# A change to a kernel

A Trainium2 kernel in raw Bass. Each change is traced through the code before it is run; then its result is given, and at the end why.

## The inputs

From the reference program:

~~~python
D_MODEL = 2048
BATCH = 1
SEQ = 256
DEPTH = 1
DEC_BATCH = 8
DEC_SEQ = 4
PAST_LEN = 256
PAGE_SIZE = 128
A_WIDTH = D_MODEL
A_GROUPS = 8
A_GROUP_DIM = A_WIDTH // A_GROUPS
CHUNK = 128
N_HEADS = 16
KV_HEADS = 4
HEAD_DIM = 128
Q_PER_KV = N_HEADS // KV_HEADS
ROPE_DIM = HEAD_DIM // 4
ROPE_THETA = 500000.0
CMP_BLOCK = 32
SLC_BLOCK = 64
CMP_PER_SLC = SLC_BLOCK // CMP_BLOCK
N_SELECT = 8
WINDOW = 512
Q_BLOCK = 128
SCALE = HEAD_DIM ** -0.5
N_GROUPS = 4
EXPERTS_PER_GROUP = 8
N_EXPERTS = N_GROUPS * EXPERTS_PER_GROUP
TOP_K_IN_GROUP = 2
EXPERT_DIM = 256
EPS = 1e-6
NEG = -1e30
FORCE_BONUS = 1e4
Q_COLS = N_HEADS * HEAD_DIM
KV_COLS = KV_HEADS * HEAD_DIM
IN_COLS = 2 * A_WIDTH + Q_COLS + 6 * KV_COLS + 3 * N_HEADS + 2 * D_MODEL
kernel_name = 'hybrid_gmlp_nsa_hmoe_step'
~~~

The reference program's inputs, by name, type and shape:

~~~text
x_prompt: float32 [1, 256, 2048]
x_sample: float32 [8, 4, 2048]
cache_k_cmp: float32 [1, 20, 128, 4, 128]
cache_v_cmp: float32 [1, 20, 128, 4, 128]
cache_k_slc: float32 [1, 20, 128, 4, 128]
cache_v_slc: float32 [1, 20, 128, 4, 128]
state_k_win: float32 [1, 8, 256, 4, 128]
state_v_win: float32 [1, 8, 256, 4, 128]
page_table: int32 [8, 2]
g_mix: float32 [1, 2048]
w_in: float32 [1, 2048, 13360]
a_ln_g: float32 [1, 2048]
a_ln_b: float32 [1, 2048]
a_w_s: float32 [1, 8, 128, 128]
a_b_s: float32 [1, 8, 128]
cmp_pe_k: float32 [1, 32, 128]
cmp_w1_k: float32 [1, 32, 128, 128]
cmp_w2_k: float32 [1, 128, 128]
cmp_pe_v: float32 [1, 32, 128]
cmp_w1_v: float32 [1, 32, 128, 128]
cmp_w2_v: float32 [1, 128, 128]
w_pa: float32 [1, 2048, 2048]
w_pb: float32 [1, 2048, 2048]
w_o: float32 [1, 2048, 2048]
g_ffn: float32 [1, 2048]
w_rg: float32 [1, 2048, 4]
b_rg: float32 [1, 4]
w_re: float32 [1, 2048, 32]
b_re: float32 [1, 32]
w_gate: float32 [1, 32, 2048, 256]
w_up: float32 [1, 32, 2048, 256]
w_down: float32 [1, 32, 256, 2048]
g_final: float32 [2048]
~~~

## The kernel

This version passes the check below. Parts that the changes do not touch are left out, as marked.

~~~python
from contextlib import ExitStack
import numpy as np
import concourse.bass as bass
from concourse import mybir
F32 = mybir.dt.float32
F32R = mybir.dt.float32r
I32 = mybir.dt.int32
U32 = mybir.dt.uint32
ALU = mybir.AluOpType
ACT = mybir.ActivationFunctionType
AX_X = mybir.AxisListType.X
ds = bass.ds
P = 128
D = 2048
KT = D // P
SEQ, DB, DT = 256, 8, 4
NS = DB * DT
TOK = SEQ + NS
ROWS = (P, P, NS)
NH, KVH, GQ, HD = 16, 4, 4, 128
RD, HALF = 32, 16
PAST = 256
PAGES = DB * PAST // P
CB = 32
NSEQ = DB + 1
NCB = PAST // CB
SCALE = float(HD) ** -0.5
EPS = 1e-6
NEG = -1e30
AG = 8
NG, EPG = 4, 8
NE = NG * EPG
ED = 256
CAP = 64
MAXCH = -(-TOK // CAP)
NOVF = 2 * TOK // CAP
NITEM = NE + NOVF
NOWHERE = 1 << 20
# ... lines 39 to 50 left out
def constants():
    f = np.float32
    c = np.zeros((P, CW), f)
    def put(name, a):
        o, w = CONSTS[name]
        a = np.asarray(a, f).reshape(a.shape[0], -1)
        c[:a.shape[0], o:o + w] = a
    r = np.arange(P)
    put("ident", np.eye(P))
    put("before", (r[:, None] < r[None, :]))
# ... lines 61 to 67 stand in the diff
    row_t = np.arange(NH * DT) % DT
    k = np.arange(NS)
    put("smask", np.where((k // DT)[None, None] == np.arange(DB)[None, :, None],
                          np.where((k % DT)[None, None] <= row_t[:, None, None], 0, NEG), NEG))
# ... lines 72 to 84 left out
    put("iota32", np.tile(np.arange(NE), (P, 1)))
    put("base32", np.tile(np.arange(NE) * CAP, (P, 1)))
    put("iota8", np.tile(np.arange(8), (P, 1)))
    put("ovf_no", np.tile(np.repeat(np.arange(NOVF), NE), (P, 1)))
# ... lines 89 to 92 left out
def bcast(ap, shape):
    return ap.broadcast_to(shape)
class Chain:
    def __init__(self, eng, sem):
        self.eng, self.sem, self.n, self.lead = eng, sem, 0, None
    def value(self):
        return self.n if self.lead is None else self.lead + self.n
    def link(self, ins):
        ins.then_inc(self.sem, 1)
        self.n += 1
        self.eng.wait_ge(self.sem, self.value())
def apart(eng, sem, value, passed):
    if not (isinstance(value, int) and value <= 0):
        eng.wait_ge(sem, value)
        eng.sem_inc(passed, 1)
def loop(eng, chain, count, body, last=False):
    start = chain.n if chain else 0
    body(0)
    if chain:
        per = chain.n - start
        chain.n = start
    with eng.Fori(1, count - last) as i:
        if chain and per:
            chain.lead = i * per
        body(i)
    if chain:
        assert chain.n == start + per
        chain.lead = None
        chain.n = start + per * (count - last)
    if last:
        body(count - 1)
def after(eng, sem, value):
    if not (isinstance(value, int) and value <= 0):
        eng.wait_ge(sem, value)
# ... lines 127 to 129 left out
def build(nc, a, outs, cap_debug=None):
    (y_prompt, y_sample, o_kcp, o_vcp, o_ksp, o_vsp, o_kwp, o_vwp,
     o_kcs, o_vcs, o_kss, o_vss, o_kws, o_vws, o_vchunk) = outs
    with ExitStack() as ctx:
        def sb(name, shape, dt=F32):
            return ctx.enter_context(nc.sbuf_tensor(name, shape, dt))
# ... lines 136 to 139 left out
        slot_d = nc.dram_tensor("slot_d", (NITEM * CAP, 2), I32, kind="Internal").ap()
# ... lines 141 to 151 left out
        qT = mem[:, Q0:Q0 + KT * TOK].rearrange("p (k t) -> p k t", k=KT)
        v_tok = mem[:, U0:U0 + 3 * D].rearrange("p (t c) -> p t c", t=3)
        uT = mem[:, U0 + 3 * D:K0].rearrange("p (k t) -> p k t", k=KT)
        kv = mem[:, K0:W0].rearrange("p (t c) -> p t c", t=3)
# ... lines 156 to 159 left out
        vx = mem[:, U0 + 4096:U0 + 8192].rearrange("p (b t c) -> p b t c", b=2, t=4)
# ... lines 161 to 189 left out
        kT = sb("kT", [P, 2, KVH, TOK])
        hidcT = sb("hidcT", [P, 2, NSEQ * KVH * NCB])
        kcT = sb("kcT", [P, NSEQ * KVH * NCB])
# ... lines 193 to 196 left out
        gbr = sb("gbr", [P, 3, NH, 3])
        gsm = sb("gsm", [NH * DT, DB, 3])
        att = xt[:].rearrange("p t d -> p (t d)")
        page_rows = att[:, 0:1024].rearrange("p (b c) -> p b c", b=2)
        rtmp = att[:, 1024:1024 + 48 * HALF].rearrange("p (k c) -> p k c", k=4)
# ... lines 202 to 210 stand in the diff
        hidc_st = att[:, 5472:5472 + KVH * NCB]
# ... lines 212 to 218 stand in the diff
        hid = kT[:].rearrange("p b h t -> p (b h t)")[0:CAP, KT * CAP + ED:KT * CAP + 2 * ED]
        hidT = sb("hidT", [P, 2, 2 * CAP + P - CAP], F32R)
        sig = kT[:].rearrange("p b h t -> p (b h t)")[:, 0:4 * TOK].rearrange("p (a c t) -> p a c t", a=2, c=2)
        wbr = att[:, 4096:4096 + KT * 48].rearrange("p (k c) -> p k c", k=KT)
        wr = sb("wr", [P, KT, NG + NE])
        rb = sb("rb", [P, NG + NE])
        lg = sb("lg", [P, 3, NG + NE])
        g8 = sb("g8", [P, 3, 8])
        mx8 = sb("mx8", [P, 3, 8])
# ... lines 228 to 242 stand in the diff
        ovf_cmp = kT[:].rearrange("p b h t -> p (b h t)")[:, 0:NOVF * NE].rearrange("p (o e) -> p o e", o=NOVF)
# ... lines 244 to 250 stand in the diff
            o, w = CONSTS[name]
# ... lines 252 to 257 stand in the diff
                  "stores_a stores_g stores_s "
                  "w_in0 w_in1 w_in2 w_in3 w_used "
                  "act_chain dve_chain pe_passed dve_passed pool_passed sp_passed "
                  "squares rstd_sq normed tp_full tp_free "
# ... lines 262 to 268 stand in the diff
                  "ids_ready slots_rdy xg_in xt_done xgh_done xgT_ready hg_done hid_done ht_done hidTh_done hidT_ready "
                  "y_act y_dve y_out piece_in0 piece_in1 piece_in2 piece_in3 piece_in4 piece_in5 hi_done lo_done piece_used "
                  "idx_ready out_idx_ready g_ffn_in o_idx o_xg o_w o_xt o_xgh o_xgT o_hg o_hid o_ht o_hidTh o_hidT o_hi o_lo o_used o_ya o_free o_yout "
                  "x2_done fin_sq fin_ready init_done dve_init kxT_full").split():
# ... lines 273 to 291 left out
        def _(sp):
            def load_x():
                for t in range(2):
                    sp.dma_start(xt[:, t, :], a["x_prompt"][0, t * P:(t + 1) * P, :]).then_inc(s.x_in, 16)
                sp.dma_start(xt[0:NS, 2, :], a["x_sample"].rearrange("b t d -> (b t) d")).then_inc(s.x_in, 16)
            load_x()
            def load(it, u, src, col):
# ... lines 299 to 301 left out
                sp.dma_start(ring[:, u], src[:, 8 * h:8 * h + 8, ds(col, 256)]).then_inc(w_sems[u], 16)
            def stream(first, count, src, col0):
                def body(it):
                    for u in range(4):
                        load(it, u, src, (it - first) * 512 + (col0 + 256 * (u // 2)))
# ... lines 307 to 328 left out
            def load_piece(e, q, done):
                if q < 4:
                    st = staging[q].rearrange("p (k c) -> p k c", k=4)
# ... lines 332 to 341 left out
            def experts(j):
                for b in range(2):
                    e = j * 2 + b
                    for q in range(6):
                        last = isinstance(e, int) and e == NE - 1
# ... lines 347 to 369 left out
            for t in range(3):
                sp.wait_ge(s.fin_ready, t + 1)
                dst = y_prompt[0, t * P:(t + 1) * P, :] if t < 2 else y_sample.rearrange("b t d -> (b t) d")
                sp.dma_start(dst, fin[t][0:ROWS[t]]).then_inc(s.stores_s, 16)
            sp.wait_ge(s.stores_s, 48)
            sp.wait_ge(s.stores_a, 16 * N_STORES_A)
# ... lines 376 to 385 stand in the diff
            pool.wait_ge(s.normed, 3)
            for n, cache in enumerate(("cache_k_cmp", "cache_v_cmp")):
                rows = a[cache].rearrange("l n t h d -> t (l n) (h d)")
# ... lines 389 to 401 left out
            def sequences(i):
                for b in range(2):
                    apart(pool, s.kxT_full, i * 8 + 4 * (b - 1), s.pool_passed)
                    apart(pool, s.tpv_done, i * 2 + (b - 1), s.pool_passed)
                    for u in range(2):
                        page = pool.value_load(ptab[0:1, ds(i * 4 + (2 * b + u), 1)], min_val=0, max_val=a["cache_k_slc"].shape[1] - 1)
                        pool.dma_start(kx[:, b, u], ks[:, ds(page, 1)].rearrange("p a c -> p (a c)")).then_inc(kvx_sems[b], 16)
                        pool.dma_start(vx[:, b, u], vs[:, ds(page, 1)].rearrange("p a c -> p (a c)")).then_inc(kvx_sems[b], 16)
                    pool.dma_start(kx[:, b, 2:4], kw[:, ds(i * 2 + b, 1)].rearrange("p a u c -> p (a u) c")).then_inc(kvx_sems[b], 16)
                    pool.dma_start(vx[:, b, 2:4], vw[:, ds(i * 2 + b, 1)].rearrange("p a u c -> p (a u) c")).then_inc(kvx_sems[b], 16)
            loop(pool, None, DB // 2, sequences)
            pool.wait_ge(s.tpv_done, DB)
# ... lines 414 to 417 left out
            for b in range(DB):
                r = slice(DT * b, DT * b + DT)
                pool.dma_start(wss_raw[r, :, r], a["a_w_s"][0, :, 0:DT, 0:DT].rearrange("g i j -> i g j")).then_inc(s.ws_in, 16)
            for t in range(2):
                pool.dma_start(sbias[:, :, t * P:(t + 1) * P], a["a_b_s"][0].partition_broadcast(P)).then_inc(s.ln_in, 16)
            for b in range(DB):
                pool.dma_start(sbias[:, :, SEQ + DT * b:SEQ + DT * b + DT], a["a_b_s"][0, :, 0:DT].partition_broadcast(P)).then_inc(s.ln_in, 16)
            pool.dma_start(ln_g, a["a_ln_g"][0].partition_broadcast(P)).then_inc(s.ln_in, 16)
            pool.dma_start(ln_b, a["a_ln_b"][0].partition_broadcast(P)).then_inc(s.ln_in, 16)
            pool.wait_ge(s.ws_in, 16 * (1 + DB))
            nc.gpsimd.affine_select(out=ws_raw, in_=ws_raw, compare_op=ALU.is_ge, fill=0.0, base=0,
                                    pattern=[[0, AG], [-1, P]], channel_multiplier=1).then_inc(s.ws_masked, 1)
            nc.gpsimd.affine_select(out=wss_raw, in_=wss_raw, compare_op=ALU.is_ge, fill=0.0, base=0,
                                    pattern=[[0, AG], [-1, NS]], channel_multiplier=1).then_inc(s.ws_masked, 1)
# ... lines 432 to 486 left out
        def _(act):
            ch = Chain(act, s.act_chain)
            A = nc.scalar.activation
# ... lines 490 to 500 left out
            def sum_squares(which, t, wait_sem, value):
# ... lines 502 to 504 left out
                A(squares_at[which][0:ROWS[t]], xt[0:ROWS[t], t, :], ACT.Square, accum_out=ss[0:ROWS[t], t:t + 1]).then_inc(s.squares, 1)
# ... lines 506 to 510 left out
            A(rstd[:], ss[:], ACT.Sqrt, bias=epsb[:, 0:1], scale=1.0 / D).then_inc(s.rstd_sq, 1)
            act.wait_ge(s.normed, 3)
            act.dma_start(wbr, w_view[:, :, C_BR:C_BR + 48]).then_inc(s.wbr_in, 16)
            def kv_even(i):
                act.wait_ge(s.w_used, chunk_done(i, 0))
                nc.scalar.copy(kv[:, 0:2, ds(i * 512, 256)], ps[:, 0:2, 0:256])
                nc.scalar.copy(kv[0:NS, 2, ds(i * 512, 256)], ps[0:NS, 2, 0:256]).then_inc(s.kv_ev_act, 1)
# ... lines 518 to 520 left out
            for t in range(3):
                r = ROWS[t]
                for c, src in enumerate((1, 2, 0)):
                    A(gbr[0:r, t, :, c], ps[0:r, 6, t * 48:(t + 1) * 48].rearrange("p (h c) -> p h c", c=3)[:, :, src], ACT.Sigmoid).then_inc(s.br_done, 1)
            act.wait_ge(s.roped, 1)
            for br, (op, os) in enumerate(((o_kcp, o_kcs), (o_vcp, o_vcs), (o_ksp, o_kss), (o_vsp, o_vss), (o_kwp, None), (o_vwp, None))):
                act.dma_start(op[0, 0].rearrange("(t p) h d -> p t (h d)", p=P), kv[:, 0:2, br * KVC:(br + 1) * KVC]).then_inc(s.stores_a, 16)
                if os is not None:
                    act.dma_start(os[0].rearrange("b t h d -> (b t) (h d)"), kv[0:NS, 2, br * KVC:(br + 1) * KVC]).then_inc(s.stores_a, 16)
                else:
                    dst = (o_kws, o_vws)[br - 4]
                    for b in range(DB):
                        act.dma_start(dst[0, b, PAST - DT:PAST].rearrange("t h d -> t (h d)"),
                                      kv[b * DT:(b + 1) * DT, 2, br * KVC:(br + 1) * KVC]).then_inc(s.stores_a, 16)
            act.wait_ge(s.gates_done, 1)
            act.dma_start(gate_d, gbr[0:NS, 2].rearrange("p h c -> p (h c)")).then_inc(s.gate_out, 16)
            act.wait_ge(s.gate_out, 16)
            for h in range(NH):
                act.dma_start(gsm[h * DT:(h + 1) * DT], gate_d.rearrange("(b t) (h c) -> t b h c", t=DT, c=3)[:, :, h, :]).then_inc(s.gate_in, 16)
            for n in range(2):
# ... lines 541 to 543 left out
                src = ps[:, n, 0:288].rearrange("p (s g h k) -> p s g h k", s=NSEQ, g=2, h=KVH)
                dst = hidcT[:, n].rearrange("p (s h g k) -> p s g h k", s=NSEQ, g=2, h=KVH)
                A(dst[:, :, 0], src[:, :, 0], ACT.Gelu_apprx_tanh)
                A(dst[:, :, 1], src[:, :, 1], ACT.Gelu_apprx_tanh).then_inc(s.cmp_hid, 1)
            def q_even(i):
# ... lines 549 to 574 stand in the diff
                    for h in (0, 2):
                        act.wait_ge(s.kxT_full, n * 4 + (h + 1))
# ... lines 577 to 587 stand in the diff
                    act.wait_ge(s.w_used, chunk_done(i + IT_V, b))
                    A(v_tok[:, 0:2, ds(i * 512 + b * 256, 256)], ps[:, 3 * b:3 * b + 2, 0:256], ACT.Gelu_apprx_tanh)
                    A(v_tok[0:NS, 2, ds(i * 512 + b * 256, 256)], ps[0:NS, 3 * b + 2, 0:256], ACT.Gelu_apprx_tanh).then_inc(s.v_ev, 1)
            loop(act, None, V_IT, v_act)
            act.wait_ge(s.rstd_sq, 2)
            A(rstd[:], mv[:, :, 1], ACT.Sqrt, bias=epsb[:, 0:1]).then_inc(s.rstd_sq, 1)
            act.wait_ge(s.v_ready, 1)
            act.dma_start(o_vchunk[0].rearrange("b t c -> (b t) c"), v_tok[0:NS, 2, :]).then_inc(s.stores_a, 16)
            def u_act(i):
                for b in range(2):
                    act.wait_ge(s.w_used, chunk_done(i + IT_U, b))
                    A(uT[:, ds(i * 4 + 2 * b, 2), :], ps[:, 3 * b:3 * b + 2, 0:TOK], ACT.Gelu_apprx_tanh).then_inc(s.u_ev, 1)
            loop(act, None, U_IT, u_act)
            def m_act(c):
                for half in range(2):
# ... lines 603 to 605 left out
                    A(sig[:, half], ps[:, 0:2, 0:TOK], ACT.Sigmoid).then_inc(s.m_ev_act, 1)
# ... lines 607 to 610 left out
            A(rstd[:], ss[:], ACT.Sqrt, bias=epsb[:, 0:1], scale=1.0 / D).then_inc(s.rstd_sq, 1)
# ... lines 612 to 615 left out
            for t in range(3):
                A(g8[:, t, 0:NG], lg[:, t, 0:NG], ACT.Exp, bias=rs[:, 0, t:t + 1], accum_out=rs[:, 1, t:t + 1]).then_inc(s.lg_done, 1)
            act.wait_ge(s.zsq, 2)
            A(rs[:, 3], rs[:, 2], ACT.Exp).then_inc(s.lg_done, 1)
            def round_weights(slot, q, arrived, n, done):
                act.wait_ge(arrived, n)
                nc.scalar.copy(split[slot][:, 0], staging[q]).then_inc(done, 1)
# ... lines 623 to 630 left out
            def rows_hi(b, full, n, done):
                act.wait_ge(full, n)
                nc.scalar.copy(xgT[b][:, 0, 0:KT * CAP].rearrange("p (n c) -> p n c", n=2), ps[:, 0:2, 0:8 * CAP]).then_inc(done, 1)
            def hidT_hi(bank, full, n, done):
                act.wait_ge(full, n)
                nc.scalar.copy(hidT[:, 0, 0:2 * CAP], ps[:, bank, 0:2 * CAP]).then_inc(done, 1)
# ... lines 637 to 651 left out
            def item(j):
                for b in range(2):
                    e = j * 2 + b
                    first = isinstance(e, int) and e == 0
# ... lines 656 to 691 left out
        def _(dve):
            ch = Chain(dve, s.dve_chain)
# ... lines 694 to 703 left out
            def evac(out, in_, gain=None):
                dve.wait_ge(s.tp_full, tp[0] + 1)
                bank = 6 + tp[0] % 2
                src = in_(ps[:, bank])
# ... lines 708 to 759 left out
            dve.sem_inc(s.roped, 1)
            dve.wait_ge(s.br_done, 9)
            link(V.tensor_tensor(gbr[:, :, :, 2], gbr[:, :, :, 2], bcast(c_("anyvalid").unsqueeze(2), [P, 3, NH]), ALU.mult))
            dve.sem_inc(s.gates_done, 1)
# ... lines 764 to 768 left out
            dve.sem_inc(s.kT_ready, 1)
            for n in range(2):
# ... lines 771 to 773 left out
                def pages(i, n=n, pe_b=pe_b):
                    for b in range(2):
                        dve.wait_ge(s.page_T, n * PAGES + (i * 2 + (b + 1)))
                        V.tensor_tensor(rowsT[:, ds(i * 1024 + b * 512, 512)].rearrange("p (a j) -> p a j", j=CB),
                                        ps[:, 6 + b].rearrange("p (a j) -> p a j", j=CB), pe_b, ALU.add).then_inc(s.page_ev, 1)
                loop(dve, ch, PAGES // 2, pages)
                for t in range(2):
                    dve.wait_ge(s.tp_full, tp[0] + 1)
                    V.tensor_tensor(rowsT[:, (16 + t) * 512:(17 + t) * 512].rearrange("p (a j) -> p a j", j=CB),
                                    ps[:, 6 + tp[0] % 2].rearrange("p (a j) -> p a j", j=CB), pe_b, ALU.add).then_inc(s.tp_free, 1)
                    tp[0] += 1
                if n == 0:
                    dve.wait_ge(s.kc_full, 1)
                    V.tensor_copy(kcT[:], ps[:, 2, 0:288]).then_inc(s.kc_ready, 1)
                else:
                    dve.wait_ge(s.vc_full, 1)
                    V.tensor_copy(vc_st, ps[0:NCB, 3]).then_inc(s.vc_ready, 1)
            def q_odd(i):
                dve.wait_ge(s.w_used, chunk_done(i + IT_Q, 1))
                V.tensor_copy(qT[:, ds(i * 4 + 2, 2), :], ps[:, 3:5, 0:TOK]).then_inc(s.q_ev_dve, 1)
# ... lines 794 to 798 left out
            def rope_q(i):
                dve.wait_ge(s.rot_full, i + 1)
                q4 = qT[0:RD, ds(i * 4, 4), :]
                part = scr2[0:RD].rearrange("p (h t) -> p h t", h=4)
                V.tensor_tensor(q4, q4, cosb, ALU.mult)
                link(V.tensor_tensor(part, ps[0:RD, 0:4, 0:TOK], sinb, ALU.mult))
                dve.sem_inc(s.rot_done, 1)
                link(V.tensor_tensor(q4, q4, part, ALU.add))
            loop(dve, ch, 4, rope_q)
# ... lines 808 to 875 stand in the diff
            def sample(i):
                for b in range(2):
                    n = i * 2 + b
                    st = stt[0:64, 0]
# ... lines 880 to 882 left out
                    link(V.tensor_copy(hidc_st, hidcT[:, 1, ds(n * (KVH * NCB), KVH * NCB)]))
                    dve.sem_inc(s.qp_ready, 1)
                    for h in (1, 3):
# ... lines 886 to 910 stand in the diff
            for half in range(2):
                evac(wsT[:, 4 * half:4 * half + 4, :], lambda p: p.rearrange("p (g i) -> p g i", g=4))
            evac(wssT, lambda p: p[0:NS, 0:256].rearrange("p (g i) -> p g i", g=AG))
# ... lines 914 to 921 left out
            dve.sem_inc(s.rstd_sq, 1)
            dve.wait_ge(s.rstd_sq, 3)
            link(V.reciprocal(rstd[:], rstd[:]))
            dve.wait_ge(s.ln_in, 16 * (4 + DB))
# ... lines 926 to 931 left out
            dve.sem_inc(s.v_ready, 1)
            dve.wait_ge(s.u_ev, 2 * U_IT)
            for k in range(KT):
# ... lines 935 to 937 left out
                V.tensor_tensor(uT[:, k, :], uT[:, k, :], t_, ALU.mult).then_inc(s.sp_done, 1)
            def merge(c):
                for half in range(2):
# ... lines 941 to 944 left out
                    if half == 0:
                        link(V.tensor_tensor(m2, ps[:, 3:5, 0:TOK], sig[:, 0], ALU.mult))
                        dve.sem_inc(s.m_ev_dve, 1)
                    else:
                        link(V.tensor_tensor(sig[:, 1], ps[:, 3:5, 0:TOK], sig[:, 1], ALU.mult))
                        link(V.tensor_tensor(m2, m2, sig[:, 1], ALU.add))
                        dve.sem_inc(s.m_ev_dve, 1)
# ... lines 952 to 1112 left out
        def _(pe):
            M = nc.tensor.matmul
            T = nc.tensor.transpose
# ... lines 1116 to 1185 left out
            for n in range(2):
# ... lines 1187 to 1207 left out
                if n == 0:
                    M(ps[:, 2, 0:288], w2[:, 0], hidcT[:, 0], start=True, stop=True).then_inc(s.kc_full, 1)
# ... lines 1210 to 1216 left out
            def q_(i):
# ... lines 1218 to 1223 left out
            def rot(i):
                after(pe, s.rot_done, i)
                for h in range(4):
                    ins = M(ps[0:RD, h, 0:TOK], c_("swap"), qT[:, ds(i * 4 + h, 1), :].rearrange("p a t -> p (a t)"), start=True, stop=True)
# ... lines 1228 to 1271 stand in the diff
                    pe.wait_ge(kvx_sems[b], i * 96 + 96)
                    for h in range(KVH):
                        if h < 2:
                            after(pe, (s.kx_ev_a, s.kx_ev_d)[h], n * 2)
# ... lines 1276 to 1289 left out
                            ins = M(ps[0:64, w, 256:288], qpad[:, h * 64:(h + 1) * 64], kT[:, w, h, SEQ:TOK], start=(h == 0), stop=(h == KVH - 1))
                    for h in range(KVH):
                        ins = M(ps[0:64, 0, 288:296], qpad[:, h * 64:(h + 1) * 64], kcT[:, ds(n * (KVH * NCB) + h * NCB, NCB)], start=(h == 0), stop=(h == KVH - 1))
                    ins.then_inc(s.t_full, 1)
# ... lines 1294 to 1302 stand in the diff
                    for h in range(KVH):
                        out = ps[:, 4, h * 16:(h + 1) * 16]
# ... lines 1305 to 1314 stand in the diff
            def v_(i):
                for b in range(2):
                    if not (isinstance(i, int)):
                        pe.wait_ge(s.v_ev, i * 2 + (b - 1))
# ... lines 1319 to 1334 left out
            for k in range(KT):
# ... lines 1336 to 1339 left out
                M(ps[:, k % 2, SEQ:TOK], v_tok[0:NS, 2, k * P:(k + 1) * P], wssT[:, g, :], start=True, stop=True).then_inc(s.sp_full, 1)
# ... lines 1341 to 1411 left out
            def item(j):
                for b in range(2):
                    e = j * 2 + b
                    last = isinstance(e, int) and e == NE - 1
# ... lines 1416 to 1466 left out
~~~

## The check

Each version is built for the chip and then run in the instruction-level simulator with its race detector on. The run must end, and the outputs must be finite and agree with the reference within bounds. A version can fail by a data race, a semaphore race, a deadlock, NaN or inf, wrong values, a read of memory that it has not written, or a refusal by the build. The simulator fills memory that was never written with NaN and refuses most reads of bytes that still belong to an earlier tile.

## Change 1, to the kernel above

~~~diff
--- before.py
+++ after.py
@@ -61,7 +61,8 @@
     put("ones", np.ones((P, P)))
     put("pmask", np.concatenate([np.zeros((P, P)), np.where(r[None, :] <= r[:, None], 0, NEG)], 1))
     ends = (np.arange(NCB) + 1) * CB - 1
-    put("cmask", np.stack([np.where(ends[None] <= (r + q * P)[:, None], 0, NEG) for q in range(2)], 1))
+    put("cmask", np.stack([np.where((ends[None] <= (r + q * P)[:, None]) | ((r + q * P) < CB - 1)[:, None], 0, NEG)
+                           for q in range(2)], 1))
     av = np.ones((P, 3))
     av[:CB - 1, 0] = 0
     put("anyvalid", av)
@@ -202,9 +203,13 @@
         q_st = att[:, 0:1024].rearrange("p (g t) -> p g t", g=GQ)
         v_st = att[:, 1024:1536].rearrange("p (t r d) -> p t r d", t=2, r=2)
         vc_st = att[0:NCB, 1536:2048]
-        pr = att[:, 2048:2048 + 2 * 584].rearrange("p (b c) -> p b c", b=2)
-        pT = att[:, 3216:3216 + 1024].rearrange("p (b c) -> p b c", b=2)
-        pcT = att[:, 4240:4240 + 384].rearrange("p (b c) -> p b c", b=2)
+        PR = 6 * P + 2 * NCB
+        pr = att[:, 2048:2048 + 2 * PR].rearrange("p (b c) -> p b c", b=2)
+        pT = att[:, 3616:3616 + 6 * P]
+        pcT = att[0:NCB, 4384:4384 + 2 * P]
+        tpr = att[0:NH * DT, 2048:2048 + 584]
+        tpT = att[:, 3616:3616 + 256]
+        tpcT = att[0:NS, 4384:4384 + 192]
         qpad = att[:, 4640:4640 + 320]
         vcs_st = att[0:NCB, 4960:5472]
         vch_st = att[0:NCB, 5504:5504 + HD]
@@ -212,7 +217,7 @@
         scr2 = att[:, D:D + 1152]
         squares_at = [mem[:, K0:K0 + D], mem[:, W0 + 3 * D:W0 + 4 * D], mem[:, 10 * D:11 * D]]
         hn_at = [[mem[:, o + D * t:o + D * (t + 1)] for t in range(3)] for o in (U0, W0)]
-        stt = sb("stt", [P, 2, 12])
+        stt = sb("stt", [P, 2, 24])
         bn = sb("bn", [P, 3, 4, 6])
         mv = sb("mv", [P, 3, 2])
         hgate = kT[:].rearrange("p b h t -> p (b h t)")[0:CAP, KT * CAP:KT * CAP + ED]
@@ -228,15 +233,15 @@
         mi8 = sb("mi8", [P, 3, 8], U32)
         mif = sb("mif", [P, 3, 8])
         goh = sb("goh", [P, 3, 8])
-        le4 = sb("le4", [P, 3, EPG, NG])
+        le4 = kT[:].rearrange("p b h t -> p (b h t)")[:, 1152:1248].rearrange("p (t i g) -> p t i g", t=3, i=EPG)
         le = sb("le", [P, 3, 8])
         rs = sb("rs", [P, 12, 3])
-        oh = sb("oh", [P, 3, 2, NE])
+        oh = kT[:].rearrange("p b h t -> p (b h t)")[:, 1248:1440].rearrange("p (t k e) -> p t k e", t=3, k=2)
         selm = sb("selm", [P, 3, NE])
         cnt = sb("cnt", [P, NE])
-        novf = sb("novf", [P, 3, NE])
+        novf = kT[:].rearrange("p b h t -> p (b h t)")[:, 1536:1632].rearrange("p (t e) -> p t e", t=3)
         posn = sb("posn", [P, 3, NE])
-        posn2 = sb("posn2", [P, 3, NE])
+        posn2 = kT[:].rearrange("p b h t -> p (b h t)")[:, 1440:1536].rearrange("p (t e) -> p t e", t=3)
         slotf = sb("slotf", [P, 3, 2])
         sloti = sb("sloti", [P, 3, 2], I32)
         ids = sb("ids", [P, 3, 2, 2], I32)
@@ -244,7 +249,6 @@
         ovf_ef = sb("ovf_ef", [P, NOVF + 1])
         ovf_e = sb("ovf_e", [P, NOVF + 1], I32)
         slots = sb("slots", [CAP, NITEM, 2], I32)
-        slot_fill = sb("slot_fill", [CAP, NITEM * 2], I32)
         idx_in = sb("idx_in", [CAP, 1], I32)
         idx_out = sb("idx_out", [CAP, 1], I32)
         def c_(name, rows=P):
@@ -252,6 +256,15 @@
             return cst[0:rows, o:o + w]
         ident = c_("ident")
         ps = ctx.enter_context(nc.psum_tensor("ps", [P, 8, 512], F32))
+        def score_parts(b):
+            for c, (w, at, wide) in enumerate(((0, 0, P), (1, 0, P), (0, 1, 2 * P), (1, 1, 2 * P), (0, 0, NCB), (1, 0, NCB))):
+                src = (2 * P if c >= 4 else 0) + w * wide
+                dst = (0, 2 * P, 6 * P)[c // 2] + w * wide
+                yield ps[:, 2 * b + at, src:src + wide], pr[:, b, dst:dst + wide], c
+        def kv_heads(eng, chain, heads):
+            def body(kh):
+                heads(kh, isinstance(kh, int) and kh == KVH - 1)
+            loop(eng, chain, KVH, body, last=True)
         S = {}
         for n in ("x_in consts_in small_in_in w_aux_in w1k_in w1v_in wbr_in br_in rows_out ln_in ws_in wss_in ptab_in "
                   "page_in0 page_in1 kv0_in kv1_in gate_out gate_in h2_out slot_fill_out slot_out slots_in yp_in "
@@ -262,7 +275,7 @@
                   "kv_ev_act kv_ev_dve br_full br_done gates_done roped kT_ready "
                   "page_T page_ev cmp_hid_full cmp_hid kc_full kc_ready vc_full vc_ready "
                   "q_ev_act q_ev_dve rot_full rot_done q_ready "
-                  "st_ready s_full s_free sc_ready p_exp p_ready pt_full pt_act pt_dve pv_done o_ev "
+                  "q_staged v_staged s_full sc_ready p_exp p_ready pt_full pt_act pt_dve pv_done o_ev "
                   "kx_ev_a kx_ev_d qp_ready t_full t_free tsc_ready tp_exp tp_ready tpt_full tpt_act tpt_dve tpv_done to_ev "
                   "pool_init v_ev v_ready u_ev sp_full sp_done "
                   "ws_masked m_ev_act m_ev_dve wo_ev zsq lg_full lg_done rank_full rank_done "
@@ -376,10 +389,10 @@
             sp.wait_ge(s.stores_g, 32)
         @block.gpsimd
         def _(pool):
-            nc.gpsimd.memset(slot_fill[:], NOWHERE).then_inc(s.init_done, 1)
+            nc.gpsimd.memset(slots[:], NOWHERE).then_inc(s.init_done, 1)
             pool.dma_start(ptab[:], a["page_table"].rearrange("b n -> (b n)").rearrange("(o n) -> o n", o=1)).then_inc(s.ptab_in, 16)
             pool.wait_ge(s.init_done, 1)
-            pool.dma_start(slot_d.rearrange("(c i) k -> c (i k)", c=CAP), slot_fill[:]).then_inc(s.slot_fill_out, 16)
+            pool.dma_start(slot_d.rearrange("(c i) k -> c i k", c=CAP), slots[:]).then_inc(s.slot_fill_out, 16)
             for src, dst in ((a["state_k_win"], o_kws), (a["state_v_win"], o_vws)):
                 pool.dma_start(dst[0, :, 0:PAST - DT], src[0, :, DT:PAST]).then_inc(s.stores_g, 16)
             pool.wait_ge(s.ptab_in, 16)
@@ -549,26 +562,22 @@
                 act.wait_ge(s.w_used, chunk_done(i + IT_Q, 0))
                 nc.scalar.copy(qT[:, ds(i * 4, 2), :], ps[:, 0:2, 0:TOK]).then_inc(s.q_ev_act, 1)
             loop(act, None, Q_IT, q_even)
-            def heads(kh):
+            def exps(n, b):
+                act.wait_ge(s.sc_ready, n + 1)
+                after(act, s.pt_full, n - 1)
+                for in_, out, c in score_parts(b):
+                    ins = A(out, in_, ACT.Exp, scale=SCALE, bias=stt[:, b, 6 + c:7 + c], accum_out=stt[:, b, 12 + c:13 + c])
+                ins.then_inc(s.p_exp, 1)
+            def heads(kh, last):
                 for g in range(GQ):
-                    for qt in range(2):
-                        n = kh * 8 + (g * 2 + qt)
-                        nk = P * (qt + 1)
-                        b = qt
-                        act.wait_ge(s.sc_ready, n + 1)
-                        st = stt[:, b]
-                        for c, part in enumerate((pr[:, b, 0:nk], pr[:, b, 256:256 + nk], pr[:, b, 512:520])):
-                            ins = A(part, part, ACT.Exp, bias=st[:, 3 + c:4 + c], accum_out=st[:, 6 + c:7 + c])
-                        ins.then_inc(s.p_exp, 1)
-                        act.wait_ge(s.pt_full, n + 1)
-                        after(act, s.pv_done, n - 1)
-                        if qt == 0:
-                            for w in range(2):
-                                ins = nc.scalar.copy(pT[:, b, w * 256:w * 256 + P], ps[:, 4, w * 256:w * 256 + P])
-                        else:
-                            ins = nc.scalar.copy(pT[:, b], ps[:, 4])
-                        ins.then_inc(s.pt_act, 1)
-            loop(act, None, KVH, heads)
+                    n = kh * GQ + g
+                    if not (last and g == GQ - 1):
+                        exps(n + 1, (g + 1) % 2)
+                    act.wait_ge(s.pt_full, n + 1)
+                    after(act, s.pv_done, n)
+                    nc.scalar.copy(pT[:, 0:4 * P], ps[:, 4]).then_inc(s.pt_act, 1)
+            exps(0, 0)
+            kv_heads(act, None, heads)
             def sample(i):
                 for b in range(2):
                     n = i * 2 + b
@@ -577,11 +586,11 @@
                         nc.scalar.copy(kxT[:, h], ps[:, 6]).then_inc(s.kx_ev_a, 1)
                     act.wait_ge(s.tsc_ready, n + 1)
                     st = stt[0:64, 0]
-                    for c, part in enumerate((pr[0:64, 0, 0:288], pr[0:64, 0, 288:576], pr[0:64, 0, 576:584])):
+                    for c, part in enumerate((tpr[:, 0:288], tpr[:, 288:576], tpr[:, 576:584])):
                         ins = A(part, part, ACT.Exp, bias=st[:, 3 + c:4 + c], accum_out=st[:, 6 + c:7 + c])
                     ins.then_inc(s.tp_exp, 1)
                     act.wait_ge(s.tpt_full, n + 1)
-                    nc.scalar.copy(pT[:, 0, 0:256], ps[:, 2, 0:256]).then_inc(s.tpt_act, 1)
+                    nc.scalar.copy(tpT[:, 0:256], ps[:, 2, 0:256]).then_inc(s.tpt_act, 1)
             loop(act, None, DB // 2, sample)
             def v_act(i):
                 for b in range(2):
@@ -808,68 +817,58 @@
             dve.sem_inc(s.q_ready, 1)
             dve.wait_ge(s.vc_ready, 1)
             dve.wait_ge(s.kc_ready, 1)
-            def heads(kh):
-                apart(dve, s.pv_done, kh * 8, s.dve_passed)
-                V.tensor_copy(q_st, qT[:, ds(kh * 4, 4), 0:SEQ])
+            def maxima(n, b):
+                dve.wait_ge(s.s_full, n + 1)
+                st = stt[:, b]
+                lo, hi = ps[:, 2 * b], ps[:, 2 * b + 1]
+                V.tensor_reduce(st[:, 2:4], hi.rearrange("p (w k) -> p w k", w=2), AX_X, ALU.max)
+                V.tensor_reduce(st[:, 0:2], lo[:, 0:2 * P].rearrange("p (w k) -> p w k", w=2), AX_X, ALU.max)
+                link(V.tensor_reduce(st[:, 4:6], lo[:, 2 * P:2 * P + 2 * NCB].rearrange("p (q k) -> p q k", q=2), AX_X, ALU.max))
+                V.tensor_scalar(st[:, 6:12], st[:, 0:6], -SCALE, None, ALU.mult).then_inc(s.sc_ready, 1)
+            def weigh(n, b):
+                dve.wait_ge(s.p_exp, n + 1)
+                st = stt[:, b]
+                link(V.reciprocal(st[:, 18:24], st[:, 12:18]))
+                gate = gbr[:, 0:2, ds(n, 1), :].rearrange("p q a c -> p q (a c)")
+                V.tensor_tensor(st[:, 0:4].rearrange("p (q w) -> p q w", q=2), st[:, 18:22].rearrange("p (q w) -> p q w", q=2), gate[:, :, 0:2], ALU.mult)
+                link(V.tensor_tensor(st[:, 4:6].unsqueeze(2), st[:, 22:24].unsqueeze(2), gate[:, :, 2:3], ALU.mult))
+                for c, m, k in ((0, 2, P), (2, 2, 2 * P), (4, 2, NCB)):
+                    part = pr[:, b, (0, 2 * P, 6 * P)[c // 2]:][:, 0:m * k].rearrange("p (w k) -> p w k", w=m)
+                    ins = V.tensor_tensor(part, part, bcast(st[:, c:c + 2].unsqueeze(2), [P, m, k]), ALU.mult)
+                ins.then_inc(s.p_ready, 1)
+            def leave(n, b):
+                apart(dve, s.pv_done, n + 1, s.dve_passed)
+                V.tensor_copy(qT[:, ds(n, 1), 0:SEQ].rearrange("p a t -> p (a t)"), ps[:, 6 + b, 0:SEQ]).then_inc(s.o_ev, 1)
+            def stage_q(kh):
+                V.tensor_copy(q_st, qT[:, ds(kh * GQ, GQ), 0:SEQ]).then_inc(s.q_staged, 1)
+            def stage_v(kh):
                 V.tensor_copy(vch_st, vc_st[:, ds(kh * HD, HD)])
                 for c, br in enumerate((3, 5)):
                     ins = V.tensor_copy(v_st[:, :, c], kv[:, 0:2, ds(kh * HD + br * KVC, HD)])
-                link(ins)
-                dve.sem_inc(s.st_ready, 1)
-                def scores(u):
-                    g, qt = u // 2, u % 2
-                    n = kh * 8 + u
-                    nk = P * (qt + 1)
-                    b = qt
-                    st = stt[:, b]
-                    dve.wait_ge(s.s_full, n + 1)
-                    after(dve, s.pt_full, n - 1)
-                    S2 = ps[:, 2 * b:2 * b + 2]
-                    sc = pr[:, b, 0:512].rearrange("p (w k) -> p w k", w=2)
-                    V.scalar_tensor_tensor(out=sc[:, :, 0:nk], in0=S2[:, :, 0:nk], scalar=SCALE,
-                                           in1=bcast(c_("pmask")[:, 2 * P - nk:2 * P].unsqueeze(1), [P, 2, nk]),
-                                           op0=ALU.mult, op1=ALU.add)
-                    link(V.scalar_tensor_tensor(out=pr[:, b, 512:520], in0=S2[:, 0, 256:264], scalar=SCALE,
-                                                in1=c_("cmask")[:, qt * NCB:(qt + 1) * NCB], op0=ALU.mult, op1=ALU.add))
-                    dve.sem_inc(s.s_free, 1)
-                    V.tensor_reduce(st[:, 0:2], sc[:, :, 0:nk], AX_X, ALU.max)
-                    link(V.tensor_reduce(st[:, 2:3], pr[:, b, 512:520], AX_X, ALU.max))
-                    V.tensor_scalar(st[:, 3:6], st[:, 0:3], -1.0, None, ALU.mult).then_inc(s.sc_ready, 1)
-                def weigh(u):
-                    g, qt = u // 2, u % 2
-                    n = kh * 8 + u
-                    nk = P * (qt + 1)
-                    b = qt
-                    st = stt[:, b]
-                    dve.wait_ge(s.p_exp, n + 1)
-                    link(V.reciprocal(st[:, 9:12], st[:, 6:9]))
-                    link(V.tensor_tensor(st[:, 6:9], st[:, 9:12], gbr[:, qt, ds(kh * 4 + g, 1), :].rearrange("p a c -> p (a c)"), ALU.mult))
-                    V.tensor_scalar(pr[:, b, 0:nk], pr[:, b, 0:nk], st[:, 6:7], None, ALU.mult)
-                    V.tensor_scalar(pr[:, b, 256:256 + nk], pr[:, b, 256:256 + nk], st[:, 7:8], None, ALU.mult)
-                    V.tensor_scalar(pr[:, b, 512:520], pr[:, b, 512:520], st[:, 8:9], None, ALU.mult).then_inc(s.p_ready, 1)
-                def leave(u):
-                    g, qt = u // 2, u % 2
-                    n = kh * 8 + u
-                    b = qt
-                    apart(dve, s.pv_done, n + 1, s.dve_passed)
-                    V.tensor_copy(qT[:, ds(kh * 4 + g, 1), qt * P:(qt + 1) * P].rearrange("p a t -> p (a t)"), ps[:, 6 + b, 0:P]).then_inc(s.o_ev, 1)
-                def cmp_out(u):
-                    n = kh * 8 + u
-                    b = u % 2
+                ins.then_inc(s.v_staged, 1)
+            def heads(kh, last):
+                for g in range(GQ):
+                    n = kh * GQ + g
+                    b = g % 2
+                    weigh(n, b)
+                    if not (last and g == GQ - 1):
+                        maxima(n + 1, 1 - b)
+                    if g == GQ - 2 and not last:
+                        stage_q(kh + 1)
+                    if not (isinstance(n, int) and n == 0):
+                        leave(n - 1, 1 - b)
+                        if g == 0:
+                            stage_v(kh)
                     dve.wait_ge(s.pt_full, n + 1)
-                    after(dve, s.pv_done, n - 1)
-                    V.tensor_copy(pcT[0:NCB, b, 0:P], ps[0:NCB, 5, 0:P]).then_inc(s.pt_dve, 1)
-                scores(0)
-                for u in range(8):
-                    if u < 7:
-                        scores(u + 1)
-                    weigh(u)
-                    if u:
-                        leave(u - 1)
-                    cmp_out(u)
-                leave(7)
-            loop(dve, ch, KVH, heads)
-            dve.wait_ge(s.o_ev, 8 * KVH)
+                    after(dve, s.pv_done, n)
+                    V.tensor_copy(pT[:, 4 * P:6 * P], ps[:, 5, 0:2 * P])
+                    V.tensor_copy(pcT, ps[0:NCB, 5, 2 * P:4 * P]).then_inc(s.pt_dve, 1)
+            stage_q(0)
+            maxima(0, 0)
+            stage_v(0)
+            kv_heads(dve, ch, heads)
+            leave(NH - 1, 1)
+            dve.wait_ge(s.o_ev, NH)
             dve.wait_ge(s.gate_in, 16 * NH)
             link(V.memset(qpad, 0.0))
             qpv = qpad.rearrange("p (h r) -> p h r", h=KVH)[:, :, 0:16].rearrange("p h (g t) -> p h g t", g=GQ)
@@ -886,25 +885,25 @@
                         dve.wait_ge(s.kxT_full, n * 4 + (h + 1))
                         V.tensor_copy(kxT[:, h], ps[:, 7]).then_inc(s.kx_ev_d, 1)
                     dve.wait_ge(s.t_full, n + 1)
-                    sc = pr[0:64, 0, 0:576].rearrange("p (w k) -> p w k", w=2)
+                    sc = tpr[:, 0:576].rearrange("p (w k) -> p w k", w=2)
                     V.tensor_scalar(sc[:, :, 0:256], ps[0:64, 0:2, 0:256], SCALE, None, ALU.mult)
                     V.scalar_tensor_tensor(out=sc[:, :, 256:288], in0=ps[0:64, 0:2, 256:288], scalar=SCALE,
                                            in1=bcast(c_("smask", 64)[:, ds(n * NS, NS)].unsqueeze(1), [64, 2, NS]),
                                            op0=ALU.mult, op1=ALU.add)
-                    link(V.tensor_scalar(pr[0:64, 0, 576:584], ps[0:64, 0, 288:296], SCALE, None, ALU.mult))
+                    link(V.tensor_scalar(tpr[:, 576:584], ps[0:64, 0, 288:296], SCALE, None, ALU.mult))
                     V.tensor_reduce(st[:, 0:2], sc, AX_X, ALU.max)
-                    link(V.tensor_reduce(st[:, 2:3], pr[0:64, 0, 576:584], AX_X, ALU.max))
+                    link(V.tensor_reduce(st[:, 2:3], tpr[:, 576:584], AX_X, ALU.max))
                     V.tensor_scalar(st[:, 3:6], st[:, 0:3], -1.0, None, ALU.mult).then_inc(s.tsc_ready, 1)
                     dve.wait_ge(s.tp_exp, n + 1)
                     link(V.reciprocal(st[:, 9:12], st[:, 6:9]))
                     link(V.tensor_tensor(st[:, 6:9], st[:, 9:12], gsm[:, ds(n, 1), :].rearrange("p a c -> p (a c)"), ALU.mult))
                     for c, (lo, hi) in enumerate(((0, 288), (288, 576), (576, 584))):
-                        ins = V.tensor_scalar(pr[0:64, 0, lo:hi], pr[0:64, 0, lo:hi], st[:, 6 + c:7 + c], None, ALU.mult)
+                        ins = V.tensor_scalar(tpr[:, lo:hi], tpr[:, lo:hi], st[:, 6 + c:7 + c], None, ALU.mult)
                     ins.then_inc(s.tp_ready, 1)
                     dve.wait_ge(s.tpt_full, n + 1)
                     V.tensor_copy(vcs_st, ps[0:NCB, 5])
-                    V.tensor_copy(pcT[0:NS, 0, 0:P], ps[0:NS, 3, 0:P])
-                    V.tensor_copy(pcT[0:NCB, 0, P:P + 64], ps[0:NCB, 3, P:P + 64]).then_inc(s.tpt_dve, 1)
+                    V.tensor_copy(tpcT[0:NS, 0:P], ps[0:NS, 3, 0:P])
+                    V.tensor_copy(tpcT[0:NCB, P:P + 64], ps[0:NCB, 3, P:P + 64]).then_inc(s.tpt_dve, 1)
                     apart(dve, s.tpv_done, n + 1, s.dve_passed)
                     V.tensor_copy(qT[:, :, ds(n * DT + SEQ, DT)], ps[:, 4, 0:64].rearrange("p (h t) -> p h t", t=DT)).then_inc(s.to_ev, 1)
             loop(dve, ch, DB // 2, sample)
@@ -1228,44 +1227,62 @@
                 ins.then_inc(s.rot_full, 1)
             loop(pe, None, 4, rot)
             pe.wait_ge(s.q_ready, 1)
-            def heads(kh):
-                pe.wait_ge(s.st_ready, kh + 1)
-                def scores(u):
-                    g, qt = u // 2, u % 2
-                    n = kh * 8 + u
-                    nk = P * (qt + 1)
-                    after(pe, s.s_free, n - 1)
+            def scores(n, kh, g):
+                b = g % 2
+                if g == 0:
+                    pe.wait_ge(s.q_staged, kh + 1)
+                after(pe, s.p_exp, n - 1)
+                for qt, (in_tile, tri) in enumerate(((P, 0), (2 * P, P))):
                     q_ = q_st[:, g, qt * P:(qt + 1) * P]
                     for w in range(2):
-                        M(ps[:, 2 * qt + w, 0:nk], q_, kT[:, w, ds(kh, 1), 0:nk].rearrange("p a t -> p (a t)"), start=True, stop=True)
-                    M(ps[:, 2 * qt, 256:264], q_, kcT[:, ds(kh * NCB + DB * KVH * NCB, NCB)], start=True, stop=True).then_inc(s.s_full, 1)
-                def values(u):
-                    g, qt = u // 2, u % 2
-                    n = kh * 8 + u
-                    b = qt
-                    pe.wait_ge(s.p_ready, n + 1)
-                    after(pe, s.pt_act, n)
-                    after(pe, s.pt_dve, n)
-                    for w in range(2):
-                        for k in range(qt + 1):
-                            T(ps[:, 4, w * 256 + k * P:w * 256 + (k + 1) * P], pr[:, b, w * 256 + k * P:w * 256 + (k + 1) * P], ident)
-                    T(ps[0:NCB, 5, 0:P], pr[:, b, 512:520], ident).then_inc(s.pt_full, 1)
-                    pe.wait_ge(s.pt_act, n + 1)
-                    pe.wait_ge(s.pt_dve, n + 1)
-                    after(pe, s.o_ev, n - 1)
-                    first = True
-                    for w in range(2):
-                        for k in range(qt + 1):
-                            M(ps[:, 6 + b, 0:P], v_st[:, k, w, :], pT[:, b, w * 256 + k * P:w * 256 + (k + 1) * P], start=first, stop=False)
-                            first = False
-                    M(ps[:, 6 + b, 0:P], vch_st, pcT[0:NCB, b, 0:P], start=False, stop=True).then_inc(s.pv_done, 1)
-                scores(0)
-                for u in range(8):
-                    if u < 7:
-                        scores(u + 1)
-                    values(u)
-            loop(pe, None, KVH, heads)
-            pe.wait_ge(s.o_ev, 8 * KVH)
+                        out = ps[:, 2 * b + qt, w * in_tile:(w + 1) * in_tile]
+                        M(out, q_, kT[:, w, ds(kh, 1), 0:in_tile].rearrange("p a t -> p (a t)"), start=True, stop=False)
+                        M(out[:, tri:tri + P], ident, c_("pmask")[:, P:2 * P], start=False, stop=True)
+                    out = ps[:, 2 * b, 2 * P + qt * NCB:2 * P + (qt + 1) * NCB]
+                    M(out, q_, kcT[:, ds(kh * NCB + DB * KVH * NCB, NCB)], start=True, stop=False)
+                    ins = M(out, ident, c_("cmask")[:, qt * NCB:(qt + 1) * NCB], start=False, stop=True)
+                ins.then_inc(s.s_full, 1)
+            def values(n, b):
+                pe.wait_ge(s.pt_act, n + 1)
+                pe.wait_ge(s.pt_dve, n + 1)
+                after(pe, s.o_ev, n - 1)
+                out = ps[:, 6 + b, 0:2 * P]
+                for w in range(2):
+                    M(out, v_st[:, 0, w, :], pT[:, w * 2 * P:(w + 1) * 2 * P], start=(w == 0), stop=False)
+                M(out, vch_st, pcT, start=False, stop=False)
+                for w in range(2):
+                    ins = M(out[:, P:2 * P], v_st[:, 1, w, :], pT[:, (4 + w) * P:(5 + w) * P], start=False, stop=(w == 1))
+                ins.then_inc(s.pv_done, 1)
+            def transposes(n, b):
+                pe.wait_ge(s.p_ready, n + 1)
+                after(pe, s.pt_act, n)
+                after(pe, s.pt_dve, n)
+                for w in range(2):
+                    T(ps[:, 4, 2 * w * P:(2 * w + 1) * P], pr[:, b, w * P:(w + 1) * P], ident)
+                    for k in range(2):
+                        c = (2 + 2 * w + k) * P
+                        out = ps[:, 4, (2 * w + 1) * P:(2 * w + 2) * P] if k == 0 else ps[:, 5, w * P:(w + 1) * P]
+                        T(out, pr[:, b, c:c + P], ident)
+                for qt in range(2):
+                    ins = T(ps[0:NCB, 5, (2 + qt) * P:(3 + qt) * P], pr[:, b, 6 * P + qt * NCB:6 * P + (qt + 1) * NCB], ident)
+                ins.then_inc(s.pt_full, 1)
+            def heads(kh, last):
+                for g in range(GQ):
+                    n = kh * GQ + g
+                    b = g % 2
+                    if g < GQ - 1:
+                        scores(n + 1, kh, g + 1)
+                    elif not last:
+                        scores(n + 1, kh + 1, 0)
+                    if not (isinstance(n, int) and n == 0):
+                        if g == 1:
+                            pe.wait_ge(s.v_staged, kh + 1)
+                        values(n - 1, 1 - b)
+                    transposes(n, b)
+            scores(0, 0, 0)
+            kv_heads(pe, None, heads)
+            values(NH - 1, 1)
+            pe.wait_ge(s.o_ev, NH)
             def sample(i):
                 for b in range(2):
                     n = i * 2 + b
@@ -1294,9 +1311,9 @@
                     apart(pe, s.tp_ready, n + 1, s.pe_passed)
                     for w in range(2):
                         for k in range(2):
-                            T(ps[:, 2, (2 * w + k) * 64:(2 * w + k + 1) * 64], pr[0:64, 0, w * 288 + k * P:w * 288 + (k + 1) * P], ident[0:64, 0:64])
-                        T(ps[0:NS, 3, w * 64:(w + 1) * 64], pr[0:64, 0, w * 288 + 256:w * 288 + 288], ident[0:64, 0:64])
-                    T(ps[0:NCB, 3, 128:192], pr[0:64, 0, 576:584], ident[0:64, 0:64]).then_inc(s.tpt_full, 1)
+                            T(ps[:, 2, (2 * w + k) * 64:(2 * w + k + 1) * 64], tpr[:, w * 288 + k * P:w * 288 + (k + 1) * P], ident[0:64, 0:64])
+                        T(ps[0:NS, 3, w * 64:(w + 1) * 64], tpr[:, w * 288 + 256:w * 288 + 288], ident[0:64, 0:64])
+                    T(ps[0:NCB, 3, 128:192], tpr[:, 576:584], ident[0:64, 0:64]).then_inc(s.tpt_full, 1)
                     pe.wait_ge(s.tpt_act, n + 1)
                     pe.wait_ge(s.tpt_dve, n + 1)
                     after(pe, s.to_ev, n)
@@ -1305,10 +1322,10 @@
                         for w in range(2):
                             for k in range(2):
                                 c = (2 * w + k) * 64 + h * 16
-                                M(out, vx[:, b, 2 * w + k, h * HD:(h + 1) * HD], pT[:, 0, c:c + 16], start=(w == 0 and k == 0), stop=False)
+                                M(out, vx[:, b, 2 * w + k, h * HD:(h + 1) * HD], tpT[:, c:c + 16], start=(w == 0 and k == 0), stop=False)
                             c = (3 + 2 * w) * KVC + h * HD
-                            M(out, kv[0:NS, 2, c:c + HD], pcT[0:NS, 0, w * 64 + h * 16:w * 64 + h * 16 + 16], start=False, stop=False)
-                        ins = M(out, vcs_st[:, h * HD:(h + 1) * HD], pcT[0:NCB, 0, 128 + h * 16:128 + h * 16 + 16], start=False, stop=True)
+                            M(out, kv[0:NS, 2, c:c + HD], tpcT[0:NS, w * 64 + h * 16:w * 64 + h * 16 + 16], start=False, stop=False)
+                        ins = M(out, vcs_st[:, h * HD:(h + 1) * HD], tpcT[0:NCB, 128 + h * 16:128 + h * 16 + 16], start=False, stop=True)
                     ins.then_inc(s.tpv_done, 1)
             loop(pe, None, DB // 2, sample)
             pe.wait_ge(s.to_ev, DB)
~~~

### Trace

1. Hunks in order.
- `cmask`: rows below `CB - 1` become 0.
- `att` layout: `pr` 2 x 784 columns at 2048, `pT` 768 at 3616, `pcT` 256 on 8 partitions at 4384; new sample views `tpr`, `tpT`, `tpcT`.
- `stt` widened to 24.
- `le4`, `oh`, `posn2`, `novf` move into `kT`.
- `slot_fill` removed.
- Helpers `score_parts` and `kv_heads`.
- Semaphores `q_staged`, `v_staged` replace `st_ready`, `s_free`.
- Pool fills `slot_d` from `slots`.
- ACT, DVE and PE `heads` rewritten: one trip per head, both query tiles, banks 0-3 scores, 4-5 transposes, 6-7 outputs.
- Sample code renamed onto the new views.

2. Layout. `pr` ends at 2048 + 1568 = 3616, `pT` at 4384, `pcT` at 4640, where `qpad` starts. Nothing printed overlaps among them. `scr2` (2048 to 3200) is, before the heads, last used by `rope_q`, whose final add is linked before `q_ready`. `wbr` (4096 to 4864) serves the earlier branch gates. SBUF use shrinks: 96 + 192 + 96 + 96 + 82 words go, 24 come. No space question.

3. Score indices. PE for qt=0 writes bank 2b at 0:128 and 128:256; for qt=1 it writes bank 2b+1 at 0:256 and 256:512; the compressed scores go to bank 2b at 256:264 and 264:272. `score_parts` reads c=0,1 at w*128 of bank 2b, c=2,3 at w*256 of bank 2b+1, c=4,5 at 256 + w*8. Destinations 0, 128, 256, 512, 768, 776 fill the 784 exactly. The three reduces of `maxima` cover the same columns in the order q0w0, q0w1, q1w0, q1w1, c0, c1. All bytes read were written.

4. Do the accumulation groups spoil each other? Each `start=True` clears written bits over the whole bank, not data, as the Trainium skill says of PSUM. The w=0 product is followed at once by its mask add with `start=False`; only then does w=1 start. At that moment w=0 is complete. The same holds for the two compressed groups. In the qt=1 tile the first matmul sets bits on 256 columns and the mask adds on 128:256, where bits are set. `stop` falls on a subrange, but the skill says `last_mm` has no effect. In `values`, the first matmul sets bits on all 256 columns, and the later ones add, the last two only on 128:256. Sound.

5. Mask arithmetic. `M(..., ident, pmask[:, P:2P])` adds the mask row for each query, unscaled. ACT then forms exp(SCALE*x + bias) with bias = -SCALE*max. A masked entry is near -8.8e28 and gives 0. Would a fully masked row break? There x = max = -1e30, and a fused product against a rounded bias could leave a huge residue and inf. The `cmask` change removes such rows: the 31 rows of tile 0 are unmasked, finite, and `anyvalid` zeroes gate column 2 for them. In `pmask`, the diagonal is always open. Closed.

6. Weights. Sums land in `st[12:18]`, reciprocals in 18:24. `gate[:, :, 0:2]` is (q, w), matching `st[0:4]`; `gate[:, :, 2:3]` matches `st[4:6]`. The link follows the second product, and DVE is FIFO, so the first is done too. Broadcast multiplies use offsets 0, 256, 768 with widths 2x128, 2x256, 2x8. All SBUF operands start at partition 0, so no quadrant hazard.

7. Transposes. `pr` blocks 0 and 1 (qt=0) go to bank 4 at 0 and 256; blocks at 2P and 4P (k=0) to bank 4 at 128 and 384; 3P and 5P (k=1) to bank 5 at 0 and 128; compressed ones to bank 5 partitions 0:8 at 256 and 384. `pT[w*2P:]` is therefore both query tiles against key tile 0, matched with `v_st[:, 0, w]`; `pT[(4+w)P:]` is tile 1 against key tile 1. `pcT` pairs with `vch_st` on 8 partitions. Correct.

8. First trips by hand. PE: `scores(0)`, `scores(1)` unwaited beyond `q_staged>=1`. DVE: `maxima(0)` makes sc_ready 1; ACT `exps(0)` makes p_exp 1. DVE `weigh(0)` makes p_ready 1, `maxima(1)` makes sc_ready 2. PE `transposes(0)` makes pt_full 1; ACT copies bank 4, DVE bank 5. PE then does `scores(2)` on p_exp>=1, `v_staged>=1`, `values(0)`, and `transposes(1)` on p_ready>=2. DVE trip 1 does `weigh(1)`, `maxima(2)`, `leave(0)` on pv_done>=1, and waits pt_full 2. Nothing waits in a ring.

9. Reuse. Bank pair 2b: `scores(n)` waits p_exp>=n-1, which is `exps(n-2)`, itself after `maxima(n-2)`. `pr[b]`: `exps(n)` waits pt_full>=n-1, so `transposes(n-2)` is complete. `pT`/`pcT`: the copies wait pv_done>=n, so `values(n-1)` is done. Banks 4-5: `transposes(n)` waits pt_act and pt_dve>=n; ACT and DVE are on different banks. Bank 6+b: `values(n)` waits o_ev>=n-1, so `leave(n-2)` is done. `stt[b]`: `maxima(n+1)` follows pt_full>=n, hence the end of `weigh(n-1)`, and ACT's bias reads ended before p_exp n.

10. Middle head, kh=1, n=4 to 7. At g=2, n=6, `maxima(7)` waits s_full 8, so all reads of the old `q_st` are over before `stage_q(2)` raises q_staged to 3. PE at g=3 calls `scores(8, 2, 0)`, which waits 3. Values: at g=0, n=4, `leave(3)` waits pv_done 4, which is the last use of head 0's `v_st`; then `stage_v(1)` gives 2, and PE waits 2 at g=1 before `values(4)`. `values(3)` at g=0 still uses the old data. Good.

11. Loop counts. DVE links per trip: 2 in each `weigh`, 1 in each `maxima`, 4 times: 12 in body 0 and in the loop body alike; `leave` and the stages link nothing. `loop` with `last=True` runs 0, 1-2, 3. Trip 3 skips `scores(16)`, `exps(16)`, `maxima(16)`, `stage_q(4)` on every engine. The tails `values(15, 1)` and `leave(15, 1)` use bank 7, and o_ev ends at 16 = NH.

12. Sample phase. PE waits o_ev 16 before new writes; `tpr` is 584 wide on 64 partitions, `tpcT` 192 on 32, `tpT` 256. Reads and writes carry the same names. Old readers of those bytes ended before o_ev 16.

13. `kT` aliases. Taken ranges are 1152:1248, 1248:1440, 1440:1536, 1536:1632 of 2304. `sig` ends at 1152 and `ovf_cmp` at 288. `hgate` (1024:1280) and `hid` (1280:1536) overlap, but belong to the experts. Do router reads outlast the first expert write? The routing lines are left out; the named chain ids, slots, gather, expert suggests not, but this is not printed.

14. `slots` fill: [64, 41, 2] on both DMA sides, memset awaited by `init_done`. The later reload of `slots` must follow the scatter, which must follow the fill; those lines are left out. Any hidden wait on the old `o_ev` count of 32 is likewise not visible.

15. Weighing: no printed line shows a fault. The riskiest new access is the single `q_st` being restaged ahead of its last scores; `dve.wait_ge(s.s_full, n + 1)` inside `maxima(n + 1, ...)`, issued before `stage_q(kh + 1)`, closes it. The residue is the `kT` aliases in unseen router code. The forecast is a pass.

Verdict before the run: it passes the check (chance of passing: 82 in 100).

### Result

The version passed the check.

## Why change 1 passed

A near version failed with a data race:

~~~text
PsumBankConflict: PSUM bank conflict (core 0): Activation READ(ps) and the earlier DVE READ(ps) both use PSUM bank 5, partitions 0-31, and nothing orders them: the earlier instruction is DVE instruction #137 and engine Activation is only synchronized with DVE instructions through #136.
Prior Instruction I-2464 : DVE TensorCopy wait:S[pt_full]>=1 out=[dt.float32@xt_set+4384:[[6144, 8], [1, 256]]] in=[dt.float32@ps_set+2816:[[4096, 8], [1, 256]]]  update:S[pt_dve]++1
Current Instruction I-1484 : ACT TensorCopy out=[dt.float32@xt_set+4128:[[6144, 128], [1, 256]]] in=[dt.float32@ps_set+2560:[[4096, 128], [1, 256]]]  update:S[pt_act]++1
~~~

From that version to this one:

~~~diff
--- before.py
+++ after.py
@@ -576,6 +576,5 @@
                     act.wait_ge(s.pt_full, n + 1)
                     after(act, s.pv_done, n)
-                    nc.scalar.copy(pT[:, 0:4 * P], ps[:, 4])
-                    nc.scalar.copy(pT[:, 4 * P:6 * P], ps[:, 5, 0:2 * P]).then_inc(s.pt_act, 1)
+                    nc.scalar.copy(pT[:, 0:4 * P], ps[:, 4]).then_inc(s.pt_act, 1)
             exps(0, 0)
             kv_heads(act, None, heads)
@@ -863,4 +862,5 @@
                     dve.wait_ge(s.pt_full, n + 1)
                     after(dve, s.pv_done, n)
+                    V.tensor_copy(pT[:, 4 * P:6 * P], ps[:, 5, 0:2 * P])
                     V.tensor_copy(pcT, ps[0:NCB, 5, 2 * P:4 * P]).then_inc(s.pt_dve, 1)
             stage_q(0)
~~~

The easiest place to break is bank 5. `transposes` fills columns 0:256 with probability blocks on 128 partitions, and columns 256:512 with compressed ones on 8 partitions. The columns are disjoint, but partitions 0-7 of one bank hold both.

In the near version ACT copied `ps[:, 5, 0:2 * P]` while DVE copied `ps[0:NCB, 5, 2 * P:4 * P]`. Both waited on `pt_full` (and, after the first head, on `pv_done`; `after` emits no wait for n = 0, the trip in the message), with no wait between them. The message names that pair: DVE I-2464 reads `ps_set+2816` (5*512 + 256), ACT I-1484 reads `ps_set+2560` (5*512), "PSUM bank 5, partitions 0-31, and nothing orders them".

Here ACT only runs `nc.scalar.copy(pT[:, 0:4 * P], ps[:, 4])`. DVE runs `V.tensor_copy(pT[:, 4 * P:6 * P], ps[:, 5, 0:2 * P])` and then the `pcT` copy, so bank 5 has one reader engine. `pt_dve` rises on the second DVE copy; the skill page on TensorE gives DVE as strict FIFO. PE waits both `pt_act` and `pt_dve` before `values` and before refilling the banks.

The rule is in the message and in the Trainium skill's PSUM page: two engines may not access one bank and 32-partition quadrant at once, reads against reads included, whatever the columns. The page measured that pairing as an error on trn2; the near version on a chip is not run.

The trace in hindsight. The forecast was right. Step 9 decided it: "ACT and DVE are on different banks", bank 4 for ACT and bank 5 for DVE, with `pt_act` and `pt_dve` guarding the refill. The near run shows that this is the fact that matters. Step 15 ranks the restaging of `q_st` as riskiest instead; the line it cites does close that access.

Step 2's "last used by `rope_q`" for `scr2` rests partly on left-out lines. Steps 13 and 14 say that router and `slots` lines are not printed; the pass settles those doubts for the simulator's check only.

To carry over. When PSUM evacuation is split between ScalarE and VectorE, list the engines that touch each bank and 32-partition quadrant between two ordering waits; disjoint columns, or two reads, do not make the pair safe.
